# A change to a kernel

A Trainium2 kernel in Tile. Each change is traced through the code before it is run; then its result is given, and at the end why.

## The inputs

From the reference program:

~~~python
D_MODEL = 1024
BATCH = 1
SEQ = 1024
DEPTH = 1
CTX_LEN = 256
GRID_W = 64
D_MIX = D_MODEL
W_A = D_MIX // 4
W_B = D_MIX // 4
W_C = D_MIX // 4
W_D = D_MIX - W_A - W_B - W_C
MLSTM_HEADS = 4
MLSTM_HD = W_A // MLSTM_HEADS
MLSTM_CHUNK = 64
SGU_GROUPS = 4
SGU_GD = W_B // SGU_GROUPS
SGU_CHUNK = 128
CONV_WIDTH = 31
CONV_PAD = CONV_WIDTH // 2
S5_P = 16
S5_GROUPS = W_D // S5_P
S5_N = 64
D_FF = -(-8 * D_MODEL // (3 * 256)) * 256
ALPHA = (2 * DEPTH) ** 0.25
BETA = (8 * DEPTH) ** -0.25
LN_EPS = 1e-5
OFF_B = 4 * W_A + 4 * MLSTM_HEADS
OFF_C = OFF_B + 2 * W_B
OFF_D = OFF_C + 2 * W_C
P_IN = OFF_D + W_D
kernel_name = 'hybrid_parallel_mlstm_sgu_conv_s5_dit'
_first_inputs = setup_inputs
_narrow_inputs = setup_inputs
~~~

## The kernel

This version passes the check below. Parts that the changes do not touch are left out, as marked.

~~~python
import math
from contextlib import ExitStack
import numpy as np
import concourse.bass as bass
import concourse.tile as tile
from concourse import mybir
F32 = mybir.dt.float32
F32R = mybir.dt.float32r
I32 = mybir.dt.int32
AF = mybir.ActivationFunctionType
ALU = mybir.AluOpType
MUL, ADD, SUB, MAX, MIN = ALU.mult, ALU.add, ALU.subtract, ALU.max, ALU.min
# ... lines 13 to 17 left out
class Slices:
    def __init__(self, t):
        self.t, self.o = t, 0
    def __call__(self, shape, rows=128):
        n = 1
        for s in shape:
            n *= s
        x = self.t[0:rows, self.o:self.o + n]
        self.o += n
        assert self.o <= self.t.shape[1]
        if len(shape) == 2:
            x = x.rearrange("p (a b) -> p a b", b=shape[1])
        elif len(shape) == 3:
            x = x.rearrange("p (a b c) -> p a b c", b=shape[1], c=shape[2])
        return x
def exp_acc(e, x, shape, cut):
    v = e.nc.vector
    xs, n, r, p, o = (cut(shape) for _ in range(5))
    b = cut(shape).bitcast(I32)
    v.tensor_scalar(xs, x, -100.0, 100.0, op0=MAX, op1=MIN)
    v.tensor_scalar(n, xs, 1.4426950408889634, MAGIC, op0=MUL, op1=ADD)
# ... lines 39 to 49 left out
def s5_pre(e, pool, a_re, a_im, log_dt, b_re, b_im, c_re, c_im, d_skip):
# ... lines 51 to 59 stand in the diff
    q(rows[:, 1], a_im.rearrange("o d (P i) n -> (o d P) (i n)", i=2))
    q(ld, log_dt.rearrange("o d (P i) -> (o d P) i", i=2))
    q(rows[0:8, 3, 0:32], d_skip.rearrange("o (P x) -> (o P) x", x=32))
    for i, x in enumerate((b_re, b_im)):
        q(Bt[:, i], x.rearrange("o (P i) n p -> (i n) (o P) p", i=2))
# ... lines 65 to 75 stand in the diff
            for h in range(2):
                pe.matmul(pc[gi * 64:(gi + 1) * 64, (ri * 2 + h) * 64:(ri * 2 + h + 1) * 64], lhsT=crow[:, ri, h, :],
                          rhs=eye[:, gi], start=True, stop=True)
    cut = Slices(pool.tile([128, 2080], F32, name="s5Yg", tag="s5Yg"))
# ... lines 80 to 86 left out
    dt, _, _ = exp_acc(e, lam[:, 2, :], [16], cut)
# ... lines 88 to 106 left out
    S.hi8, S.lo8 = t16("s5hi8", True), t16("s5lo8", True)
# ... lines 108 to 111 left out
    v.tensor_scalar(S.hi8, f8, 3072.0, 3072.0, op0=ADD, op1=SUB)
    v.tensor_tensor(S.lo8, f8, S.hi8, op=SUB)
    PS = [128, 16, 9]
    lidx = bc(e.jrow[:, None, 0:9], PS)
    lx, f, n, q1, s1, s2 = (cut([16, 9]) for _ in range(6))
# ... lines 117 to 123 left out
    a.activation(s1, f, AF.Sin, scale=math.pi)
    a.activation(s2, f, AF.Sin, scale=math.pi / 2)
    S.pr, S.pi = pool.tile(PS, F32, name="s5pr"), pool.tile(PS, F32, name="s5pi")
    v.tensor_tensor(q1, s1, s1, op=MUL)
# ... lines 128 to 130 left out
    v.tensor_tensor(S.pi, n, mag, op=MUL)
    v.tensor_scalar(n, q1, -2.0, 1.0, op0=MUL, op1=ADD)
    v.tensor_tensor(S.pr, n, mag, op=MUL)
    S.r8 = t16("s5r8", True)
# ... lines 135 to 151 left out
    v.tensor_tensor(ci, ci, t, op=SUB)
# ... lines 153 to 159 stand in the diff
        v.tensor_tensor(tb, Bt[:, 1], cid, op=MUL)
        v.tensor_tensor(S.Bb[:, d, 0], S.Bb[:, d, 0], tb, op=SUB)
        v.tensor_tensor(S.Bb[:, d, 1], Bt[:, 0], cid, op=MUL)
        v.tensor_tensor(tb, Bt[:, 1], crd, op=MUL)
        v.tensor_tensor(S.Bb[:, d, 1], S.Bb[:, d, 1], tb, op=ADD)
    S.CT = CT
    S.dd = pool.tile([32, 8, 16], F32, name="s5dd")
    v.tensor_tensor(S.dd, bc(dsk[:, :, None], [32, 8, 16]), bc(e.dl16[0:32, None, :], [32, 8, 16]), op=MUL)
    return S
NP = 2
def s5_unit_tables(e, S, u, tp, wp):
# ... lines 171 to 177 left out
    for d in range(2):
# ... lines 179 to 191 left out
        t2 = wp.tile(WS, F32, name="s5tc", tag="s5tc")
# ... lines 193 to 199 stand in the diff
                                 w[:, pp * 2 + x].rearrange("n s p -> n (s p)"), e.ident)
            a.copy(WT[:, pp * 2:pp * 2 + 2, d], ps.rearrange("p (x r n) -> p x r n", x=2, r=2))
# ... lines 202 to 205 left out
        t1, t2 = (wp.tile(VS, F32, name=f"s5t{x}", tag=f"s5t{x}") for x in "ab")
# ... lines 207 to 209 left out
        t1, t2 = (wp.tile(VS, F32, name=f"s5t{x}", tag=f"s5t{x}") for x in "ab")
# ... lines 211 to 214 left out
    BD = wp.tile([128, 4, NP, 32], F32, name="s5BD", tag="s5BD")
    nc.gpsimd.memset(BD, 0.0)
    Bf = S.Bb.rearrange("n d r P p -> n (d r) P p")[:, :, P0:P0 + NP]
    v.tensor_copy(BD[0:64, :, :, 0:16], Bf[0:64])
# ... lines 219 to 225 stand in the diff
                for ri in range(2):
# ... lines 227 to 231 left out
        P2 = slice(pp * 2, pp * 2 + 2)
        a.copy(TT[:, P2, 7:15], pv[:, :, 0])
        a.copy(TT[:, P2, 0:7], pv[:, :, 1, 0:7])
        v.tensor_tensor(TT[:, P2, 7], TT[:, P2, 7], pv[:, :, 1, 7], op=ADD)
# ... lines 236 to 242 stand in the diff
    Ec, Es = (tp.tile([128, 2, NP, 160], F32, name=f"s5E{x}") for x in "cs")
    for d in range(2):
        f, n = Es[:, d], wp.tile([128, NP, 160], F32, name="s5ta", tag="s5ta")
        for P in range(NP):
# ... lines 247 to 253 left out
        a.activation(n, f, AF.Sin, scale=math.pi / 2)
        a.activation(f, f, AF.Sin, scale=math.pi)
# ... lines 256 to 258 left out
        a.activation(n, n, AF.Copy, scale=-4.0, bias=2.0)
        v.tensor_tensor(f, f, n, op=MUL)
    T = Env()
    T.WT, T.V, T.M, T.Ec, T.Es = WT, V, M, Ec, Es
    return T
def s5_unit(e, S, T, u, U, Yg, wp):
# ... lines 265 to 276 stand in the diff
                    pe.matmul(X[gi * 64:(gi + 1) * 64, ri, :], lhsT=T.WT[:, P, d, ri, gi * 64:(gi + 1) * 64],
                              rhs=U(2 * (P0 + P) + gi), start=True, stop=True)
            t1, t2, s = (wp.tile([128, 2, 160], F32, name=f"s5{x}", tag=f"s5{x}") for x in ("r1", "r2", "sc"))
# ... lines 280 to 289 left out
            r8 = bc(S.r8[:, dp:dp + 1], [128, 160])
            for ri in range(2):
# ... lines 292 to 298 stand in the diff
            v.tensor_tensor(o[:, 0], q1[:, 0], q2[:, 1], op=SUB)
            v.tensor_tensor(o[:, 1], q1[:, 1], q2[:, 0], op=ADD)
            SS.append(SD)
        for gi in range(2):
            o = psy[gi][:, P * 128:(P + 1) * 128]
# ... lines 304 to 311 left out
    for gi in range(2):
        for t2 in range(2):
            a.activation(Yg.rearrange("c t (P i q) -> c t P i q", i=2, q=16)[:, t2 * 4:t2 * 4 + 4, P0:P0 + NP, gi, :],
                         psy[gi].rearrange("c (P t q) -> c t P q", t=8, q=16)[:, t2 * 4:t2 * 4 + 4], AF.Gelu_apprx_tanh)
def s5_out(e, Yg, y0, yT, gw, gb, wp):
# ... lines 317 to 334 stand in the diff
HO = (0, 2, 1, 3)
# ... lines 336 to 353 left out
def mlstm_gates(e, Gk, page, kp):
    nc = e.nc
    v, a, pe = nc.vector, nc.scalar, nc.tensor
    G = Env()
    N = 104
    cut = Slices(page)
    Gt = cut([2, 2, 40]).rearrange("p a b (c d) -> p a b c d", c=4)
    pv = Gk.rearrange("p c (d k h) -> p k d h c", d=2, k=2)
    for k in range(2):
# ... lines 363 to 369 stand in the diff
                      rhs=e.ident, start=True, stop=True)
    IF = cut([2, 128])
# ... lines 372 to 375 left out
    I, F = IF[0:N, 0], IF[0:N, 1]
    t, b, av, A, lf = (cut([128], N) for _ in range(5))
    a.activation(t, F, AF.Abs)
    a.activation(t, t, AF.Exp, scale=-1.0)
# ... lines 380 to 382 left out
    v.tensor_tensor(av, I, b, op=SUB)
    v.tensor_tensor_scan(A, bc(e.zero[0:N, 0:1], [N, 128]), av, NEG, op0=ADD, op1=MAX)
# ... lines 385 to 391 stand in the diff
    be, gm, m, mp, em = (rr[:, i] for i in range(5))
# ... lines 393 to 395 left out
    v.tensor_tensor(mp, be, rst, op=ADD)
    v.tensor_tensor_scan(m, mp, gm, NEG, op0=ADD, op1=MAX)
    v.tensor_tensor(mp[:, 1:N], m[:, 0:N - 1], rst[:, 1:N], op=ADD)
    v.memset(mp[:, 0:1], NEG)
    v.tensor_tensor(em, be, m, op=SUB)
# ... lines 401 to 412 stand in the diff
        q = slice(h * 64, h * 64 + 64)
        for d in range(2):
            v.tensor_copy(G.dec[q, :, d, :],
                          ps[q, d * 64:d * 64 + 40].rearrange("p (r h c) -> p r h c", r=2, h=2)[:, :, h, :])
    v.tensor_scalar(A, A, col[:, 1:2], None, op0=MAX)
    Q = cut([3, 128])
    nc.gpsimd.memset(Q, 0.0)
    hl = kp.tile([128, 4, 128], F32R, name="mhl", tag="mD", bufs=2)
# ... lines 421 to 425 left out
    G.AL, G.R = [], []
    for d in range(2):
# ... lines 428 to 436 left out
        for x, (s1, s2) in enumerate(((hi, nh), (lo, nl))):
# ... lines 438 to 440 left out
            src = src if d == 0 else src[:, ::-1]
# ... lines 442 to 448 stand in the diff
    for d in range(2):
        a.activation(G.TW[:, :, d], ps[:, 0:3 * N].rearrange("p (i n) -> p i n", i=3)[:, :, d * 64:d * 64 + 40], AF.Exp)
    return G
def mlstm_states(e, G, kxc, vxc, kT, vx, C, wp):
# ... lines 453 to 455 left out
    def delta(ps, d, i, k, vv):
        ke = wp.tile([128, 4, 64], F32, name="mke", bufs=2)
        v.tensor_tensor(ke, k.rearrange("p (h k) -> p h k", h=4),
                        bc(G.TW[:, 0, d].rearrange("p (h c) -> p h c", h=4)[:, :, i:i + 1], [128, 4, 64]), op=MUL)
        for h in range(4):
# ... lines 461 to 467 stand in the diff
    for i in range(2):
        ps = bank()
        for d in range(2):
# ... lines 471 to 473 left out
                v.tensor_copy(C0[:, :, d], ps[:, :, d])
# ... lines 475 to 481 stand in the diff
        if c < 7:
            delta(ps, 0, 2 + c, kps[:, 0:256], vx[:, c])
            step(C[:, c + 1, :, 0], C[:, c, :, 0], 0, 2 + c, ps[:, :, 0])
        if c:
            delta(ps, 1, 9 - c, kps[:, 0:256], vx[:, c])
            a.copy(C[:, c - 1, :, 1], ps[:, :, 1])
    for c in range(7, 0, -1):
        o = C[:, c - 1, :, 1]
        step(o, C[:, c, :, 1], 1, 9 - c, o)
    G.C = C
def mlstm_chunk(e, G, c, qT, kT, vx, hb, wp):
# ... lines 493 to 505 stand in the diff
            pe.matmul(I[hh][:, r * 130:(r + 1) * 130], lhsT=qT[q, r, tk],
                      rhs=G.C[q, c, r].rearrange("p d x -> p (d x)"), start=True, stop=True)
    for d in range(2):
        i = 2 + c if d == 0 else 9 - c
        wi = G.TW[:, 1, d].rearrange("p (r h c) -> p r h c", r=2, h=2)
        for hh in range(2):
            v.tensor_tensor(tmp[:, d, hh * 2:hh * 2 + 2], I[hh][:, 0:260].rearrange("p (r d x) -> p r d x", r=2, d=2)[:, :, d],
# ... lines 513 to 519 stand in the diff
                  start=False, stop=False)
        pe.matmul(ps, lhsT=G.AL[d][0:104], rhs=bc(e.sel2[0:104, i * 4:i * 4 + 4, None], [104, 4, 128]),
                  start=False, stop=True)
        D = wp.tile([128, 4, 128], F32, name="mD", tag="mD", bufs=2)
        a.activation(D.rearrange("p h t -> p (h t)"), ps, AF.Exp)
# ... lines 525 to 531 stand in the diff
    r = wp.tile([128, 2, 2, 2], F32, name="mr")
    for d in range(2):
        i = 2 + c if d == 0 else 9 - c
        dn = tmp[:, d, :, 64].rearrange("p (h r) -> p h r", h=2)
        g = G.TW[:, 2, d].rearrange("p (r h c) -> p h r c", r=2, h=2)[:, :, :, i]
# ... lines 537 to 544 left out
def mlstm_norm(e, hb, sq, c0, nw, sig, yT, wp, NC=4):
    nc = e.nc
    v, a, pe = nc.vector, nc.scalar, nc.tensor
    K = NC * 4
    X = hb.rearrange("p c h d -> p (c h) d")
    mu = wp.tile([128, K], F32, name="mmu")
    v.tensor_reduce(mu, X, axis=mybir.AxisListType.X, op=ADD)
    v.tensor_scalar(mu, mu, 1.0 / 64, None, op0=MUL)
    v.tensor_tensor(X, X, bc(mu[:, :, None], [128, K, 64]), op=SUB)
    a.activation(sq, X, AF.Square)
    v.tensor_reduce(mu, sq, axis=mybir.AxisListType.X, op=ADD)
    v.tensor_scalar(mu, mu, 1.0 / 64, 1e-5, op0=MUL, op1=ADD)
    a.activation(mu, mu, AF.Sqrt)
# ... lines 558 to 575 stand in the diff
    for j in range(2):
        v.scalar_tensor_tensor(B[:, j], ps[:, j * 128:(j + 1) * 128], lnb[:, j:j + 1], bsb[:, j], op0=MUL, op1=ADD)
    return wsT, B
def ln_stats(e, srcs, wp, tag, n):
    v = e.nc.vector
    st = wp.tile([128, len(srcs), 6], F32, name=f"{tag}st")
# ... lines 582 to 589 left out
def sgu_norm(e, gv, c0, wp):
    mv = ln_stats(e, [gv[:, c0 + i] for i in range(4)], wp, "g", 256)
# ... lines 592 to 607 stand in the diff
        v.tensor_tensor(yT[:, j, tk], t.rearrange("p c t -> p (c t)"), yT[:, j, tk], op=MUL)
def conv_taps(e, ap, j, wc, bcol, acc):
    v = e.nc.vector
    v.tensor_scalar(acc, ap[:, :, 0:64], wc[:, j, 0:1], bcol[:, j:j + 1], op0=MUL, op1=ADD)
    for k in range(1, 31):
# ... lines 613 to 627 stand in the diff
    for j in range(2):
        a.activation(y[:, j, q * 256:(q + 1) * 256], ps[:, j * 256:(j + 1) * 256], AF.Silu,
                     scale=lnw[:, j:j + 1], bias=lnb[:, j:j + 1])
D = 1024
DFF = 2816
# ... lines 633 to 643 left out
def body(tc, A, out):
# ... lines 645 to 647 left out
    e.nc, e.tc = nc, tc
# ... lines 649 to 663 stand in the diff
                return gp.dma_start(o, i, allow_slow_non_contiguous=True)
# ... lines 665 to 667 left out
        crow = cp.tile([16, 128], F32, name="crow")
# ... lines 669 to 681 left out
        vec = (("b1", "b_mod", 0, 16), ("b2", "b_mod", 16, 24), ("mnw", "mlstm_norm_w", 0, 2), ("glw", "sgu_ln_w", 0, 2),
               ("glb", "sgu_ln_b", 0, 2), ("cb", "conv_b", 0, 2), ("clw", "conv_ln_w", 0, 2), ("clb", "conv_ln_b", 0, 2),
               ("gb", "s5_glu_b", 0, 2), ("l1w", "ln1_w", 0, 8), ("l1b", "ln1_b", 0, 8))
# ... lines 685 to 691 stand in the diff
        for n, src, k0, nk in vec:
# ... lines 693 to 699 stand in the diff
        wm = A["w_mod"][0]
        mx = tc.alloc_tile_pool(name="mx", bufs=1, side="right")
        s5 = tc.alloc_tile_pool(name="s5", bufs=1)
        S = s5_pre(e, s5, *[A["s5_" + n] for n in ("a_re", "a_im", "log_dt", "b_re", "b_im", "c_re", "c_im", "d")])
        modc = cp.tile([128, 16, 2], F32, name="modc")
# ... lines 705 to 711 stand in the diff
                    k = kk * 2 + i
                    ld(w[:, i], wm[k * 128:(k + 1) * 128, 0:2 * D].rearrange("p (a c) -> p a c", a=2)[:, :, cg * 512:(cg + 1) * 512])
                for i in range(2):
# ... lines 715 to 721 stand in the diff
                for x in range(4):
# ... lines 723 to 735 left out
        cx = mx.tile([128, 2, D], F32, name="vx", tag="vx")
        ld(cx, A["ctx"][0].rearrange("(i p) d -> p i d", p=128))
        xs = []
        for i in range(4):
            if i == 1:
                mod_cols(1)
# ... lines 742 to 751 stand in the diff
        def h_tile(half, k):
# ... lines 753 to 759 stand in the diff
        for kh in range(2):
            for k in range(kh * 4, kh * 4 + 4):
                hc_tile(k)
        for half in range(2):
# ... lines 764 to 766 left out
        def wtile(srcs, nk, width, scale=None, pool_tag=None):
            raw = sg.tile([128, nk, width], F32, name="raw", tag="raw")
            o = 0
            for s in srcs:
                w = s.shape[-1]
                ld(raw[:, :, o:o + w], s.rearrange("(k p) w -> p k w", p=128))
                o += w
            hl = pool_tag([128, 2, nk, width], F32R) if pool_tag else \
                sg.tile([128, 2, nk, width], F32R, name="whl", tag="whl")
            if scale is not None:
                v.tensor_tensor(raw, raw, scale, op=MUL)
            with tc.high_priority():
                a.copy(hl[:, 0], raw)
                v.tensor_tensor(hl[:, 1], raw, hl[:, 0].bitcast(F32), op=SUB)
            return hl
        win = A["w_in"][0]
        def projT(W, halves, Hx, cps=None, mm=None, ks=range(8)):
            ps = {h: (mm or ps_mm)() for h in halves}
            cpt = ps_mm() if cps is not None else None
            for i, k in enumerate(ks):
                for n, (wi, hi) in enumerate(PASSES):
                    f = dict(start=(i == 0 and n == 0), stop=(i == 7 and n == 2))
                    for h in halves:
                        pe.matmul(ps[h], lhsT=W[:, wi, k, :], rhs=Hx[hi][h][k // 4][:, k % 4, :], **f)
                    if cps is not None:
                        pe.matmul(cpt[:, 0:256], lhsT=W[:, wi, k, :], rhs=cps[hi][:, k, :], **f)
            return ps, cpt
# ... lines 794 to 803 left out
        Gk = cp.tile([128, 10, 16], F32, name="Gk")
# ... lines 805 to 815 left out
        def mod_acc(acc, wt, c0):
            n = acc.shape[-1]
            for k in range(8):
                w = wt()
                ld(w, wm[k * 128:(k + 1) * 128, c0:c0 + n])
                if k:
                    v.scalar_tensor_tensor(acc, w, ccol[:, k:k + 1], acc, op0=MUL, op1=ADD)
                else:
                    v.tensor_scalar(acc, w, ccol[:, k:k + 1], None, op0=MUL)
        m2c = cp.tile([128, 24], F32, name="m2c")
        def mod_late(pool):
# ... lines 827 to 833 stand in the diff
        Wk = [wtile([win[kw(kh), 256:512]], 4, 256) for kh in range(2)]
        for j in range(2):
            ps = ps_mm()
# ... lines 837 to 846 left out
        for b in range(2):
            W = wtile([win[:, 2064 + b * 128:2064 + (b + 1) * 128]], 8, 128)
# ... lines 849 to 860 left out
        Yg = s5.tile([128, 8, 256], F32, name="s5Yg", tag="s5Yg")
        NU = 8 // NP
        T = T0
        for u in range(NU):
            s5_unit(e, S, T, u, Ug, Yg, s5)
            if u < NU - 1:
# ... lines 867 to 873 stand in the diff
        gp.memset(ap, 0.0)
        for j in range(2):
            ps, _ = projT(wtile([win[:, 1552 + j * 128:1552 + (j + 1) * 128]], 8, 128), (0, 1), H)
            for h in range(2):
                a.copy(ap[:, j, h * 8:h * 8 + 8, 15:79], ps[h].rearrange("p (r t) -> p r t", t=64))
            ps, _ = projT(wtile([win[:, 1808 + j * 128:1808 + (j + 1) * 128]], 8, 128), (0, 1), H)
            for h in range(2):
                th = e.tmp([128, 512], "hs").rearrange("p (r t) -> p r t", t=64)
                w_ = ap[:, j, h * 8:h * 8 + 8, 15:79]
# ... lines 883 to 892 stand in the diff
        vx = mx.tile([128, 8, 4, 65], F32, name="vx", tag="vx")
        Wv = wvg()
        for j in range(8):
            ps = ps_mm()
            projK(Wv, lat(j), ps[:, 0:272])
            evac_vg(ps, vx[:, j], 2 + j)
        def latT(o, n0, func, **kw_):
            for b in range(2):
                ps, _ = projT(wtile([win[:, n0 + b * 128:n0 + (b + 1) * 128]], 8, 128), (0, 1), H)
# ... lines 902 to 905 left out
        pg2 = st.enter_context(tc.tile_pool(name="pages2", bufs=4, reuse_waits="tile"))
        page2 = lambda shape, dt=F32: pg2.tile(shape, dt, name="pg2", tag="pg2")
        mp = tc.alloc_tile_pool(name="mixers", bufs=1, side="right", reuse_waits="tile")
        cr = mp.tile([128, 434], F32R, name="cr")
        v.tensor_copy(cr[:, 0:128], e.ident)
# ... lines 911 to 918 stand in the diff
        gv = page2([128, 8, 256])
        Wb = [wtile([win[kw(kh), 1296:1552]], 4, 256) for kh in range(2)]
        for j2 in range(4):
            ps = ps_mm()
            for i in range(2):
# ... lines 924 to 930 stand in the diff
            gp.dma_start(bsb[(g % 2) * 64:(g % 2) * 64 + 64, g // 2, :], A["sgu_b"][0, g:g + 1, :].to_broadcast([64, 128]))
# ... lines 932 to 938 stand in the diff
            for c in range(hf * 4, hf * 4 + 4):
                if c % 2 == 0:
# ... lines 941 to 953 stand in the diff
        v.scalar_tensor_tensor(s2, sc2, 1.0, col["l1w"], op0=ADD, op1=MUL)
        v.scalar_tensor_tensor(b2, sc2, 1.0, col["l1b"], op0=ADD, op1=MUL)
        v.tensor_tensor(b2, b2, sh2, op=ADD)
        def layer_norm(r, st6, dst):
# ... lines 958 to 963 left out
# ... lines 964 to 973 stand in the diff
                for n, i0 in ((("d", 2), ("c", 0)) if kk else (("b", 2), ("a", 0))):
                    src = y[n][:, :, half * 512:(half + 1) * 512]
# ... lines 976 to 999 stand in the diff
                for c in range(2):
                    v.bn_stats(st6[:, c], xn[:, c * 512:(c + 1) * 512])
                layer_norm(xn, st6, xn)
# ... lines 1003 to 1014 stand in the diff
            ld(ab[:, 0], A["ln1_w"].to_broadcast([128, D]))
            ld(ab[:, 1], A["ln1_b"].to_broadcast([128, D]))
            v.tensor_scalar(ab, ab, ALPHA, None, op0=MUL)
            g2 = page3([128, D])
            mod_acc(g2, lambda: e.tmp([128, D], "raw"), 5 * D)
# ... lines 1020 to 1026 stand in the diff
                a.copy(g2[:, j * 512:(j + 1) * 512], pss[j])
            for t in range(4):
                for i in range(2):
                    v.tensor_tensor(XN[t][:, i], XN[t][:, i], ab[:, 0], op=MUL)
                    v.tensor_tensor(XN[t][:, i], XN[t][:, i], ab[:, 1], op=ADD)
            parts = [range(0, 4), range(4, 8), range(8, 12), range(12, 16), range(16, 19), range(19, 22)]
            def w2tile(part, cq, pool_tag=None):
                n = len(part)
                cs_ = slice(cq * 256, (cq + 1) * 256)
                return wtile([w2[part[0] * 128:(part[0] + n) * 128, cs_]], n, 256,
                             scale=bc(g2[:, None, cs_], [128, n, 256]), pool_tag=pool_tag)
# ... lines 1038 to 1051 stand in the diff
                        a.copy(g[:, 0, t_], sl[h])
                        v.tensor_tensor(g[:, 1, t_], sl[h], g[:, 0, t_].bitcast(F32), op=SUB)
# ... lines 1054 to 1060 left out
                if pi < len(parts) - 1:
# ... lines 1062 to 1068 stand in the diff
                            v.tensor_tensor(y_, y_, ps, op=ADD)
                else:
                    Ws = [w2tile(part, cq, page) for cq in range(4)]
                    l2 = page3([128, 2, D])
                    ld(l2[:, 0], A["ln2_w"].to_broadcast([128, D]))
                    ld(l2[:, 1], A["ln2_b"].to_broadcast([128, D]))
                    for t in range(8):
# ... lines 1076 to 1082 stand in the diff
                            v.tensor_tensor(r[:, cs_], r[:, cs_], ps, op=ADD)
# ... lines 1084 to 1092 left out
_OUTS = [((1, 1024, 1024), 'float32')]
def kernel(**inputs):
# ... lines 1095 to 1103 left out
    shape, dtype = _OUTS[0]
# ... lines 1105 to 1109 left out
~~~

## The check

Each version is built for the chip and then run in the instruction-level simulator with its race detector on. The run must end, and the outputs must be finite and agree with the reference within bounds. A version can fail by a data race, a semaphore race, a deadlock, NaN or inf, wrong values, a read of memory that it has not written, or a refusal by the build. The simulator fills memory that was never written with NaN and refuses most reads of bytes that still belong to an earlier tile. Tile gives a tile its slot at its first write; tiles of one tag take their slots in the order in which the code first writes them, while other ready work may be reordered; a deadlock over slots is found when the kernel is built. The race detector takes semaphore waits and drains, with what follows from them, as order. Queue order serves between TensorE's matmuls and transposes, except in the row-tile case below; on another engine it does not order a compute instruction's write after an earlier compute instruction's read, whatever the distance. It also counts as data races, when nothing orders them, two engines on one PSUM bank and 32-partition quadrant, reads included; two matmuls from different row tiles of one tiling mode into one bank and quadrant; and two Pool instructions in which different Q7 cores both read or both write the same 16 partitions, the cores being counted from each operand's start partition. A wait on an engine's compute instruction covers its earlier compute instructions. Most reads of SBUF or PSUM bytes last written under another tensor's name are refused, padding included.

## Change 1, to the kernel above

~~~diff
--- before.py
+++ after.py
@@ -51,9 +51,9 @@
     nc = e.nc
     v, a, pe = nc.vector, nc.scalar, nc.tensor
     S = Env()
-    rows = e.tmp([16, 4, 128], "hs")
+    rows = pool.tile([16, 4, 128], F32, name="s5rows", tag="s5M", bufs=2)
     ld = pool.tile([16, 2], F32, name="s5ld")
-    crow = e.tmp([128, 2, 2, 64], "hs")
+    crow = pool.tile([128, 2, 2, 64], F32, name="s5crow", tag="s5M", bufs=2)
     Bt = pool.tile([128, 2, 8, 16], F32, name="s5Bt", tag="s5BD")
     q = nc.scalar.dma_start
     q(rows[:, 0], a_re.rearrange("o d (P i) n -> (o d P) (i n)", i=2))
@@ -65,11 +65,11 @@
     for i, x in enumerate((c_re, c_im)):
         q(crow[:, i], x.rearrange("o (h g) q n -> (g q) (o h) n", h=2))
     v.tensor_copy(rows[:, 2].rearrange("p (i n) -> p i n", i=2), bc(ld[:, :, None], [16, 2, 64]))
-    ps = e.ps_ax()
+    ps = e.ps("b")
     for i in range(3):
         pe.transpose(ps[:, i * 16:(i + 1) * 16], rows[:, i], e.ident[0:16, 0:16])
     pe.transpose(ps[0:32, 48:56], rows[0:8, 3, 0:32], e.ident[0:8, 0:8])
-    pc = e.ps_ax()
+    pc = e.ps("b")
     eye = e.ident.rearrange("p (P i q) -> p i P q", i=2, q=16)
     for gi in range(2):
         for ri in range(2):
@@ -153,7 +153,7 @@
     v.tensor_tensor(ci, ci, dn, op=MUL)
     S.Bb = pool.tile([128, 2, 2, 8, 16], F32, name="s5Bb")
     BS = [128, 8, 16]
-    tb = Slices(e.tmp([128, 128], "hs"))([8, 16])
+    tb = pool.tile([128, 8, 16], F32, name="s5tb", tag="s5TT")
     for d in range(2):
         crd, cid = bc(cr[:, d * 8:d * 8 + 8, None], BS), bc(ci[:, d * 8:d * 8 + 8, None], BS)
         v.tensor_tensor(S.Bb[:, d, 0], Bt[:, 0], crd, op=MUL)
@@ -193,7 +193,7 @@
         v.tensor_tensor(t2, piw, Br, op=MUL)
         v.tensor_tensor(wi, wi, t2, op=ADD)
         for pp in range(NP // 2):
-            ps = e.ps_ax()
+            ps = e.ps("b")
             for x in range(2):
                 for ri, w in enumerate((wr, wi)):
                     pe.transpose(ps[:, (x * 2 + ri) * 128:(x * 2 + ri + 1) * 128],
@@ -219,7 +219,7 @@
     v.tensor_copy(BD[64:128, :, :, 16:32], Bf[64:128])
     TT = wp.tile([32, NP, 15, 16], F32, name="s5TT", tag="s5TT")
     for pp in range(NP // 2):
-        ps = e.ps_ax()
+        ps = e.ps("b")
         for x in range(2):
             P = pp * 2 + x
             for d in range(2):
@@ -236,7 +236,7 @@
         v.tensor_tensor(TT[:, P2, 7], TT[:, P2, 7], S.dd[:, P0 + pp * 2:P0 + pp * 2 + 2], op=ADD)
     dr = e.dram.tile([32, NP, 240], F32, name="s5dr")
     e.dma(dr, TT.rearrange("p P l q -> p P (l q)"))
-    M = tp.tile([128, NP, 2, 128], F32, name="s5M", bufs=2)
+    M = tp.tile([128, NP, 2, 128], F32, name="s5M", tag="s5M", bufs=2)
     for s in range(8):
         for gi in range(2):
             e.dma(M[s * 16:(s + 1) * 16, :, gi, :], dr[gi * 16:(gi + 1) * 16, :, (7 - s) * 16:(7 - s) * 16 + 128])
@@ -265,12 +265,12 @@
     nc = e.nc
     v, a, pe = nc.vector, nc.scalar, nc.tensor
     P0 = u * NP
-    psy = [e.ps_ax()[:, 0:NP * 128] for _ in range(2)]
+    psy = [e.ps("a")[:, 0:NP * 128] for _ in range(2)]
     for P in range(NP):
         SS = []
         for d in range(2):
             dp = d * 8 + P0 + P
-            ps = e.ps_ax()
+            ps = e.ps("b")
             X = ps[:, 0:320].rearrange("p (r c) -> p r c", r=2)
             for gi in range(2):
                 for ri in range(2):
@@ -292,7 +292,7 @@
                 v.tensor_tensor_scan(t1[:, ri], r8, s[:, ri], 0.0, op0=MUL, op1=ADD)
             w = slice(31, 159)
             SD = wp.tile([128, 2, 128], F32, name=f"s5S{d}", tag=f"s5S{d}")
-            q1, q2 = (wp.tile([128, 2, 128], F32, name=f"s5{x}", tag=f"s5{x}") for x in ("q1", "q2"))
+            q1, q2 = (wp.tile([128, 2, 128], F32, name=f"s5{x}", tag=f"s5{x}") for x in ("r2", "sc"))
             v.tensor_tensor(q1, t1[:, :, w], bc(Ec[:, :, w], [128, 2, 128]), op=MUL)
             v.tensor_tensor(q2, t1[:, :, w], bc(Es[:, :, w], [128, 2, 128]), op=MUL)
             o = SD if d == 0 else SD[:, :, ::-1]
@@ -317,18 +317,18 @@
     a, v, pe = e.nc.scalar, e.nc.vector, e.nc.tensor
     for h in range(2):
         for t4 in range(2):
-            ps = e.ps_ax()
+            ps = e.ps("b")
             for t in range(4):
                 pe.transpose(ps[:, t * 128:(t + 1) * 128], Yg[:, t4 * 4 + t, h * 128:(h + 1) * 128], e.ident)
             o = y0[h].rearrange("p (c t) -> p t c", t=8)[:, t4 * 4:t4 * 4 + 4]
             a.copy(o, ps.rearrange("p (t c) -> p t c", t=4))
     for m in range(2):
         for half in range(2):
-            ps = e.ps_ax()
+            ps = e.ps("b")
             for k in range(2):
                 pe.matmul(ps, lhsT=gw[:, k, m * 128:(m + 1) * 128], rhs=y0[k][:, half * 512:(half + 1) * 512],
                           start=(k == 0), stop=(k == 1))
-            sg = e.tmp([128, 512], "hs")
+            sg = wp.tile([128, 512], F32, name="s5sg", tag="s5M", bufs=2)
             a.activation(sg, ps, AF.Sigmoid, bias=gb[:, m:m + 1])
             v.tensor_tensor(yT[:, m, half * 512:(half + 1) * 512], y0[m][:, half * 512:(half + 1) * 512], sg, op=MUL)
 NEG = -1.0e30
@@ -363,7 +363,7 @@
         v.tensor_copy(Gt[:, k, 0], pv[:, k, 0])
         v.tensor_copy(Gt[:, k, 1, :, 0:2], pv[:, k, 1, :, 1::-1])
         v.tensor_copy(Gt[:, k, 1, :, 2:10], pv[:, k, 1, :, 9:1:-1])
-    ps = e.ps_ax()
+    ps = e.ps("b")
     for k in range(2):
         for d in range(2):
             pe.matmul(ps[d * 64:d * 64 + 40, k * 128:(k + 1) * 128], lhsT=Gt[:, k, d].rearrange("p h c -> p (h c)"),
@@ -385,7 +385,7 @@
     cc = cut([2], N)
     v.tensor_copy(cc[:, 0:1], b[:, 127:128])
     v.tensor_copy(cc[:, 1:2], A[:, 127:128])
-    ps = e.ps_ax()
+    ps = e.ps("b")
     for i in range(2):
         pe.transpose(ps[0:1, i * 128:i * 128 + N], cc[:, i:i + 1], e.ident[0:N, 0:N])
     rr = cut([5, N], 1)
@@ -401,12 +401,12 @@
     dr = t[0:1, 0:N]
     v.tensor_tensor(dr, em, mp, op=ADD)
     a.activation(dr, dr, AF.Exp)
-    ps = e.ps_ax()
+    ps = e.ps("b")
     pe.matmul(ps[0:N, 0:1], lhsT=em, rhs=e.one[0:1, 0:1], start=True, stop=True)
     pe.matmul(ps[0:N, 1:2], lhsT=mp, rhs=e.one[0:1, 0:1], start=True, stop=True)
     col = cut([2], N)
     v.tensor_copy(col, ps[0:N, 0:2])
-    ps = e.ps_ax()
+    ps = e.ps("b")
     pe.matmul(ps[:, 0:N], lhsT=bc(e.one[0:1, 0:1], [1, 128]), rhs=dr, start=True, stop=True)
     G.dec = kp.tile([128, 2, 2, 10], F32, name="mdec")
     for h in range(2):
@@ -442,7 +442,7 @@
             v.tensor_tensor(RR[o], bc(src[:, None, :], [40, 4, 128]), bc(e.dl4[q, :, None], [40, 4, 128]), op=MUL)
         G.AL.append(AL)
         G.R.append(RR)
-    ps = e.ps_ax()
+    ps = e.ps("b")
     for i in range(3):
         pe.transpose(ps[:, i * N:(i + 1) * N], Q[0:N, i], e.ident[0:N, 0:N])
     G.TW = kp.tile([128, 3, 2, 40], F32, name="mTW")
@@ -461,7 +461,7 @@
             hh = h % 2
             pe.matmul(ps[hh * 64:hh * 64 + 64, h // 2, d, :], lhsT=ke[:, h, :], rhs=vv[:, h, :], start=True, stop=True)
     def bank():
-        return e.ps_ax()[:, 0:260].rearrange("p (r d x) -> p r d x", r=2, d=2)
+        return e.ps("b")[:, 0:260].rearrange("p (r d x) -> p r d x", r=2, d=2)
     def step(o, prev, d, i, add):
         for r in range(2):
             v.scalar_tensor_tensor(o[:, r], prev[:, r], G.dec[:, r, d, i:i + 1], add[:, r], op0=MUL, op1=ADD)
@@ -475,7 +475,7 @@
             else:
                 step(C[:, 7 * d, :, d], C0[:, :, d], d, i, ps[:, :, d])
     for c in range(8):
-        kps = e.ps_ax()
+        kps = e.ps("b")
         for b in range(2):
             pe.transpose(kps[:, b * 128:(b + 1) * 128], kT[:, b, c * 128:(c + 1) * 128], e.ident)
         ps = bank()
@@ -493,13 +493,13 @@
     nc = e.nc
     v, a, pe = nc.vector, nc.scalar, nc.tensor
     tk = slice(c * 128, (c + 1) * 128)
-    S = [e.ps_ax() for _ in range(2)]
+    S = [e.ps("a") for _ in range(2)]
     for r in range(2):
         for hh in range(2):
             q = slice(hh * 64, hh * 64 + 64)
             pe.matmul(S[hh][:, r * 128:(r + 1) * 128], lhsT=kT[q, r, tk], rhs=qT[q, r, tk], start=True, stop=True)
     tmp = wp.tile([128, 2, 4, 65], F32, name="mtmp")
-    I = [e.ps_ax() for _ in range(2)]
+    I = [e.ps("b") for _ in range(2)]
     for r in range(2):
         for hh in range(2):
             q = slice(hh * 64, hh * 64 + 64)
@@ -513,7 +513,7 @@
                             bc(wi[:, :, hh, i:i + 1], [128, 2, 65]), op=MUL)
     for d in range(2):
         i = 2 + c if d == 0 else 9 - c
-        ps = e.ps_ax()
+        ps = e.ps("b")
         m = e.mask[:, d, None, :]
         pe.matmul(ps, lhsT=e.identr, rhs=bc(m, [128, 4, 128]), start=True, stop=False)
         pe.matmul(ps, lhsT=bc(e.sel1[0:104, i:i + 1], [104, 128]), rhs=G.R[d][0:104].rearrange("p h t -> p (h t)"),
@@ -525,7 +525,7 @@
         for hh in range(2):
             P = D[:, hh * 2:hh * 2 + 2]
             v.tensor_tensor(P, S[hh][:, 0:256].rearrange("p (r t) -> p r t", r=2), P, op=MUL)
-        ps = e.ps_ax()
+        ps = e.ps("b")
         for x, h in enumerate(HO):
             pe.matmul(ps[:, x * 65:(x + 1) * 65], lhsT=D[:, x], rhs=vx[:, h, :], start=True, stop=True)
         v.tensor_tensor(tmp[:, d], tmp[:, d], ps[:, 0:260].rearrange("p (h x) -> p h x", h=4), op=ADD)
@@ -558,18 +558,18 @@
     v.reciprocal(mu, mu)
     v.tensor_tensor(X, X, bc(mu[:, :, None], [128, K, 64]), op=MUL)
     for r in range(2):
-        ps = e.ps_ax()
+        ps = e.ps("b")
         for c in range(NC):
             pe.transpose(ps[:, c * 128:(c + 1) * 128], hb[:, c, 2 * r:2 * r + 2].rearrange("p h d -> p (h d)"), e.ident)
         tk = slice(c0 * 128, (c0 + NC) * 128)
         v.scalar_tensor_tensor(yT[:, r, tk], ps[:, 0:NC * 128], nw[:, r:r + 1], sig[:, r, tk], op0=MUL, op1=MUL)
 def sgu_consts(e, wsl, lnb, bsb, wsT, B):
     v, a, pe = e.nc.vector, e.nc.scalar, e.nc.tensor
-    ps = e.ps_ax()
+    ps = e.ps("c")
     for g in range(4):
         pe.transpose(ps[:, g * 128:(g + 1) * 128], wsl[:, g, :], e.ident)
     a.copy(wsT.rearrange("p g t -> p (g t)"), ps)
-    ps = e.ps_ax()
+    ps = e.ps("c")
     for g in range(4):
         pe.matmul(ps[(g % 2) * 64:(g % 2) * 64 + 64, (g // 2) * 128:(g // 2 + 1) * 128],
                   lhsT=bc(e.one, [128, 64]), rhs=wsT[:, g, :], start=True, stop=True)
@@ -592,16 +592,16 @@
     for i in range(4):
         g = gv[:, c0 + i]
         e.nc.vector.tensor_scalar(g, g, mv[:, i, 0:1], mv[:, i, 1:2], op0=SUB, op1=MUL)
-def sgu_mix(e, vn, h, wsT, B, lnw, yT):
+def sgu_mix(e, vn, h, wsT, B, lnw, yT, wp):
     v, pe = e.nc.vector, e.nc.tensor
     for j in range(2):
-        ps = e.ps_ax()
+        ps = e.ps("c")
         for c in range(4):
             for x in range(2):
                 g = 2 * j + x
                 pe.matmul(ps[x * 64:x * 64 + 64, c * 128:(c + 1) * 128], lhsT=vn[:, h * 4 + c, g * 64:(g + 1) * 64],
                           rhs=wsT[:, g, :], start=True, stop=True)
-        t = e.tmp([128, 4, 128], "hs")
+        t = wp.tile([128, 4, 128], F32, name="gwl", tag="gwl")
         v.scalar_tensor_tensor(t, ps.rearrange("p (c t) -> p c t", c=4), lnw[:, j:j + 1],
                                bc(B[:, j, None, :], [128, 4, 128]), op0=MUL, op1=ADD)
         tk = slice(h * 512, (h + 1) * 512)
@@ -613,15 +613,15 @@
         v.scalar_tensor_tensor(acc, ap[:, :, k:k + 64], wc[:, j, k:k + 1], acc, op0=MUL, op1=ADD)
 def conv_norm(e, y, q, lnw, lnb, wp):
     v, a, pe = e.nc.vector, e.nc.scalar, e.nc.tensor
-    ps = e.ps_ax()
+    ps = e.ps("c")
     for i in range(2):
         for j in range(2):
             pe.transpose(ps[:, (i * 2 + j) * 128:(i * 2 + j + 1) * 128], y[:, j, (q * 2 + i) * 128:(q * 2 + i + 1) * 128], e.ident)
     mv = ln_stats(e, [ps[:, i * 256:(i + 1) * 256] for i in range(2)], wp, "c", 256)
-    xn = e.tmp([128, 2, 256], "hs")
+    xn = wp.tile([128, 2, 256], F32, name="cacc", tag="cacc")
     for i in range(2):
         v.tensor_scalar(xn[:, i], ps[:, i * 256:(i + 1) * 256], mv[:, i, 0:1], mv[:, i, 1:2], op0=SUB, op1=MUL)
-    ps = e.ps_ax()
+    ps = e.ps("c")
     for j in range(2):
         for i in range(2):
             pe.transpose(ps[:, (j * 2 + i) * 128:(j * 2 + i + 1) * 128], xn[:, i, j * 128:(j + 1) * 128], e.ident)
@@ -649,15 +649,15 @@
     st = ExitStack()
     with st:
         cp = st.enter_context(tc.tile_pool(name="const", bufs=1))
-        pg = st.enter_context(tc.tile_pool(name="pages", bufs=10))
+        pg = st.enter_context(tc.tile_pool(name="pages", bufs=9))
         sg = st.enter_context(tc.tile_pool(name="stage", bufs=2))
-        mmp = st.enter_context(tc.tile_pool(name="mm", bufs=3, space=bass.MemoryType.PSUM))
-        axp = st.enter_context(tc.tile_pool(name="ax", bufs=5, space=bass.MemoryType.PSUM))
+        pp = st.enter_context(tc.tile_pool(name="psum", bufs=1, space=bass.MemoryType.PSUM))
         e.dram = st.enter_context(tc.tile_pool(name="dram", bufs=2, space=bass.MemoryType.DRAM))
-        e.ps_ax = lambda: axp.tile([128, 512], F32, name="ax", tag="ax")
-        ps_mm = lambda: mmp.tile([128, 512], F32, name="mm", tag="mm")
+        banks = {"mm": 3, "a": 2, "b": 2, "c": 1}
+        e.ps = lambda tag: pp.tile([128, 512], F32, name=tag, tag=tag, bufs=banks[tag])
+        ps_mm = lambda: e.ps("mm")
         page = lambda shape, dt=F32: pg.tile(shape, dt, name="pg", tag="pg")
-        e.tmp = lambda shape, n: sg.tile(shape, F32, name=n, tag=n, bufs=3 if n == "hs" else 2)
+        e.tmp = lambda shape, n: sg.tile(shape, F32, name=n, tag=n)
         ld = nc.sync.dma_start
         def e_dma(o, i, slow=False):
             if slow:
@@ -685,7 +685,7 @@
         vrow = cp.tile([72, 128], F32, name="vrow")
         vcol = cp.tile([128, 72], F32, name="vcol")
         gp.memset(vrow, 0.0)
-        ps = e.ps_ax()
+        ps = e.ps("b")
         pe.transpose(ps[:, 0:16], crow, e.ident[0:16, 0:16])
         a.activation(ccol, ps[:, 0:16], AF.Silu)
         col, o = {}, 0
@@ -693,7 +693,7 @@
             nc.scalar.dma_start(vrow[o:o + nk], A[src].rearrange("o (k p) -> (o k) p", p=128)[k0:k0 + nk])
             col[n] = vcol[:, o:o + nk]
             o += nk
-        ps = e.ps_ax()
+        ps = e.ps("b")
         pe.transpose(ps[:, 0:72], vrow, e.ident[0:72, 0:72])
         a.copy(vcol, ps[:, 0:72])
         cs = ccol.rearrange("p (s k) -> p k s", s=2)
@@ -705,7 +705,7 @@
         mc = modc.rearrange("p (a j) s -> p a j s", a=2)
         b1 = col["b1"].rearrange("p (a j) -> p a j", a=2)
         def mod_cols(cg):
-            pm = [e.ps_ax() for _ in range(2)]
+            pm = [e.ps("a") for _ in range(2)]
             for kk in range(4):
                 w = page([128, 2, 2, 512])
                 for i in range(2):
@@ -715,7 +715,7 @@
                     k = kk * 2 + i
                     for j in range(2):
                         pe.matmul(pm[j][0:2], lhsT=cs[:, k, :], rhs=w[:, i, j], start=(k == 0), stop=(k == 7))
-            ps = e.ps_ax()
+            ps = e.ps("b")
             for j in range(2):
                 mrow = e.tmp([128, 512], "hs")
                 (a.copy if j else v.tensor_copy)(mrow[0:2], pm[j][0:2])
@@ -742,10 +742,10 @@
             x = page([128, 2, D]) if i else mx.tile([128, 2, D], F32, name="ap", tag="ap")
             ld(x, A["x"][0, i * 256:(i + 1) * 256].rearrange("(i p) d -> p i d", p=128))
             xs.append(x)
-        hc = [page([128, 8, 256], F32R) for _ in range(2)]
+        hc = [page([128, 8, 256], F32R), mx.tile([128, 8, 256], F32R, name="yd", tag="yd")]
         H = [[[None, None], [None, None]] for _ in range(2)]
         def hc_tile(k):
-            ps = e.ps_ax()
+            ps = ps_mm()
             for i in range(2):
                 pe.transpose(ps[:, i * 128:(i + 1) * 128], cx[:, i, k * 128:(k + 1) * 128], e.ident)
             split_mod(ps[:, 0:256], modc[:, 8 + k, 1:2], modc[:, k, 1:2], hc[0][:, k], hc[1][:, k])
@@ -753,7 +753,7 @@
             if k % 4 == 0:
                 for hl in range(2):
                     H[hl][half][k // 4] = page([128, 4, 512], F32R)
-            ps = e.ps_ax()
+            ps = ps_mm()
             for i in range(4):
                 pe.transpose(ps[:, i * 128:(i + 1) * 128], xs[half * 2 + i // 2][:, i % 2, k * 128:(k + 1) * 128], e.ident)
             split_mod(ps, modc[:, 8 + k, 0:1], modc[:, k, 0:1], H[0][half][k // 4][:, k % 4], H[1][half][k // 4][:, k % 4])
@@ -827,7 +827,7 @@
             for i in range(6):
                 acc = pool.tile([128, 512], F32, name="macc")
                 mod_acc(acc, lambda: pool.tile([128, 512], F32, name="mw", bufs=2), (4 + i) * 512)
-                ps = e.ps_ax()
+                ps = e.ps("c")
                 for j in range(4):
                     pe.matmul(ps[:, j:j + 1], lhsT=acc[:, j * 128:(j + 1) * 128], rhs=e.one, start=True, stop=True)
                 v.tensor_tensor(m2c[:, i * 4:i * 4 + 4], ps[:, 0:4], col["b2"][:, i * 4:i * 4 + 4], op=ADD)
@@ -867,7 +867,7 @@
                 T = s5_unit_tables(e, S, u + 1, s5, s5)
         gw = s5.tile([128, 2, 256], F32, name="s5gw", tag="s5TT")
         gp.dma_start(gw, A["s5_glu_w"][0].rearrange("(k p) m -> p k m", p=128))
-        y["d"] = page([128, 2, 1024])
+        y["d"] = mx.tile([128, 2, 1024], F32, name="yd", tag="yd")
         s5_out(e, Yg, [s5.tile([128, 1024], F32, name="s5U", bufs=2) for _ in range(2)], y["d"], gw, col["gb"], s5)
         s5.release()
         ap = mx.tile([128, 2, 16, 94], F32, name="ap", tag="ap")
@@ -883,10 +883,10 @@
                 with tc.high_priority():
                     a.activation(th, ps[h].rearrange("p (r t) -> p r t", t=64), AF.Tanh, scale=0.5)
                     v.scalar_tensor_tensor(w_, th, 1.0, w_, op0=ADD, op1=MUL)
-        wcr = e.tmp([31, 256], "hs")
+        wcr = mx.tile([31, 256], F32, name="wcr", tag="cacc")
         wc = mx.tile([128, 2, 31], F32, name="wc")
         gp.dma_start(wcr, A["conv_w"][0])
-        ps = e.ps_ax()
+        ps = e.ps("c")
         for j in range(2):
             pe.transpose(ps[:, j * 31:(j + 1) * 31], wcr[:, j * 128:(j + 1) * 128], e.ident[0:31, 0:31])
         v.tensor_scalar(wc, ps[:, 0:62].rearrange("p (j k) -> p j k", j=2), 0.5, None, op0=MUL)
@@ -911,8 +911,8 @@
         v.tensor_copy(cr[:, 128:434], cst[:, off["sel1"].start:off["maskb"].stop])
         e.identr, e.sel1, e.sel2 = cr[:, 0:128], cr[:, 128:138], cr[:, 138:178]
         e.mask = cr[:, 178:434].rearrange("p (d t) -> p d t", d=2)
-        G = mlstm_gates(e, Gk, page2([128, 2048]), mp)
-        C = mp.tile([128, 8, 2, 2, 65], F32, name="mC")
+        G = mlstm_gates(e, Gk, mp.tile([128, 2080], F32, name="mC", tag="mC"), mp)
+        C = mp.tile([128, 8, 2, 2, 65], F32, name="mC", tag="mC")
         mlstm_states(e, G, kxc, vxc, kT, vx, C, mp)
         qT = latT(page2([128, 2, 1024]), 0, AF.Copy)
         y["b"] = latT(page2([128, 2, 1024]), 1040, AF.Gelu_apprx_tanh)
@@ -924,7 +924,7 @@
                 projK(Wb, lat(j2 * 2 + i), ps[:, i * 256:(i + 1) * 256])
             a.activation(gv[:, j2 * 2:j2 * 2 + 2].rearrange("p i x -> p (i x)"), ps, AF.Gelu_apprx_tanh)
         y["a"] = latT(page2([128, 2, 1024]), 768, AF.Sigmoid)
-        wsl = mp.tile([128, 4, 128], F32, name="gwl")
+        wsl = mp.tile([128, 4, 128], F32, name="gwl", tag="gwl")
         bsb = mp.tile([128, 2, 128], F32, name="gbs")
         gp.dma_start(wsl, A["sgu_w"][0].rearrange("g t s -> t g s"))
         for g in range(4):
@@ -932,7 +932,7 @@
         wsT, B = sgu_consts(e, wsl, col["glb"], bsb, mp.tile([128, 4, 128], F32, name="gw"), mp.tile([128, 2, 128], F32, name="gb"))
         for hf in range(2):
             sgu_norm(e, gv, hf * 4, mp)
-            sgu_mix(e, gv, hf, wsT, B, col["glw"], y["b"])
+            sgu_mix(e, gv, hf, wsT, B, col["glw"], y["b"], mp)
         y["c"] = ap.rearrange("p j r t -> p j (r t)")[:, :, 0:D]
         hb = None
         for hf in range(2):
@@ -941,13 +941,13 @@
                     hb = mp.tile([128, 2, 4, 64], F32, name="mhb")
                 mlstm_chunk(e, G, c, qT, kT, vx[:, c], hb[:, c % 2], mp)
                 if c % 2:
-                    mlstm_norm(e, hb, e.tmp([128, 8, 64], "hs"), c - 1, col["mnw"], y["a"], y["a"], mp, NC=2)
+                    mlstm_norm(e, hb, mp.tile([128, 8, 64], F32, name="msq", tag="mD", bufs=2), c - 1, col["mnw"], y["a"], y["a"], mp, NC=2)
             for j in range(2):
-                acc = e.tmp([128, 8, 64], "hs")
+                acc = mx.tile([128, 8, 64], F32, name="cacc", tag="cacc")
                 conv_taps(e, ap[:, j, hf * 8:hf * 8 + 8], j, wc, col["cb"], acc)
                 a.copy(y["c"][:, j, hf * 512:(hf + 1) * 512], acc.rearrange("p r t -> p (r t)"))
             for q in range(hf * 2, hf * 2 + 2):
-                conv_norm(e, y["c"], q, col["clw"], col["clb"], mp)
+                conv_norm(e, y["c"], q, col["clw"], col["clb"], mx)
         mp.release()
         s2, b2 = (cp.tile([128, 8], F32, name=n) for n in ("s2", "b2"))
         g1, sh2, sc2 = (m2c[:, i * 8:(i + 1) * 8] for i in range(3))
@@ -964,10 +964,9 @@
             a.activation(dst, r, AF.Identity, scale=mv[:, 1:2], bias=mv[:, 0:1])
         XN = []
         H2 = [[[None, None], [None, None]] for _ in range(2)]
-        page3 = None
+        Y = [[[None, None], [None, None]] for _ in range(2)]
         wo = A["w_out"][0]
-        for half in range(2):
-            Y = [[[None, None], [None, None]] for _ in range(2)]
+        def out_proj(half):
             for kk in (1, 0):
                 for hl in range(2):
                     Y[hl][half][kk] = page([128, 4, 512], F32R)
@@ -976,24 +975,27 @@
                     hi, lo = (Y[hl][half][kk][:, i0:i0 + 2] for hl in range(2))
                     a.copy(hi, src)
                     v.tensor_tensor(lo, src, hi.bitcast(F32), op=SUB)
-            if half:
-                mx.release()
-                pg3 = st.enter_context(tc.tile_pool(name="pages3", bufs=6, side="right", reuse_waits="tile"))
-                page3 = lambda shape, dt=F32: pg3.tile(shape, dt, name="pg3", tag="pg3")
             for i in range(2):
                 XN.append((page2, page, page2, page2)[half * 2 + i]([128, 2, D]))
                 ld(XN[-1], A["x"][0, half * 512 + i * 256:half * 512 + (i + 1) * 256].rearrange("(i p) d -> p i d", p=128))
-            for j in range(8):
-                ps, _ = projT(wtile([wo[:, j * 128:(j + 1) * 128]], 8, 128), (half,), Y, ks=(6, 7, 2, 3, 4, 5, 0, 1))
-                t_ = e.tmp([128, 512], "hs")
-                a.activation(t_, ps[half], AF.Identity, scale=g1[:, j:j + 1])
-                pt = e.ps_ax()
+            def back(j, t_):
+                pt = ps_mm()
                 for i in range(4):
                     pe.transpose(pt[:, i * 128:(i + 1) * 128], t_[:, i * 128:(i + 1) * 128], e.ident)
                 for i in range(2):
                     x_ = XN[half * 2 + i][:, :, j * 128:(j + 1) * 128]
                     v.scalar_tensor_tensor(x_, x_, ALPHA, pt[:, i * 256:(i + 1) * 256].rearrange("p (i c) -> p i c", i=2),
                                            op0=MUL, op1=ADD)
+            last = None
+            for j in range(8):
+                ps, _ = projT(wtile([wo[:, j * 128:(j + 1) * 128]], 8, 128), (half,), Y, ks=(6, 7, 2, 3, 4, 5, 0, 1))
+                t_ = e.tmp([128, 512], "hs")
+                a.activation(t_, ps[half], AF.Identity, scale=g1[:, j:j + 1])
+                if last:
+                    back(*last)
+                last = (j, t_)
+            back(*last)
+        def ln1(half, new):
             for t in range(half * 4, half * 4 + 4):
                 xn = XN[t // 2][:, t % 2]
                 st6 = sg.tile([128, 2, 6], F32, name="l1s", tag="l1s")
@@ -1003,12 +1005,19 @@
             for k in range(8):
                 if k % 4 == 0:
                     for hl in range(2):
-                        H2[hl][half][k // 4] = (page3 if page3 else page)([128, 4, 512], F32R)
-                ps = e.ps_ax()
+                        H2[hl][half][k // 4] = new([128, 4, 512], F32R)
+                ps = e.ps("ab"[k % 2])
                 for i in range(4):
                     tt = half * 4 + i
                     pe.transpose(ps[:, i * 128:(i + 1) * 128], XN[tt // 2][:, tt % 2, k * 128:(k + 1) * 128], e.ident)
                 split_mod(ps, s2[:, k:k + 1], b2[:, k:k + 1], H2[0][half][k // 4][:, k % 4], H2[1][half][k // 4][:, k % 4])
+        out_proj(0)
+        out_proj(1)
+        ln1(0, page)
+        mx.release()
+        pg3 = st.enter_context(tc.tile_pool(name="pages3", bufs=7, side="right", reuse_waits="tile"))
+        page3 = lambda shape, dt=F32: pg3.tile(shape, dt, name="pg3", tag="pg3")
+        ln1(1, page3)
         w1, w2 = A["w_ffn_in"][0], A["w_ffn_out"][0]
         if True:
             ab = page2([128, 2, D])
@@ -1020,7 +1029,7 @@
             brow = e.tmp([1, D], "raw")
             ld(brow, A["b_mod"][:, 5 * D:6 * D])
             v.tensor_tensor(g2[0:1], g2[0:1], brow, op=ADD)
-            pss = [e.ps_ax() for _ in range(2)]
+            pss = [e.ps("b") for _ in range(2)]
             for j in range(2):
                 pe.matmul(pss[j], lhsT=bc(e.one, [128, 128]), rhs=g2[:, j * 512:(j + 1) * 512], start=True, stop=True)
             for j in range(2):
@@ -1038,14 +1047,14 @@
             for pi, part in enumerate(parts):
                 gT = []
                 for f in part:
-                    g = (page, page, page, page, page, page2, page3)[f % 7]([128, 2, 1024], F32R)
+                    g = (page, page3, page, page2, page, page3, page)[f % 7]([128, 2, 1024], F32R)
                     pg_, _ = projT(wtile([w1[:, f * 128:(f + 1) * 128]], 8, 128), (0, 1), H2)
                     sl = []
                     for h in range(2):
                         s = e.tmp([128, 512], "hs")
                         a.activation(s, pg_[h], AF.Silu)
                         sl.append(s)
-                    pu, _ = projT(wtile([w1[:, DFF + f * 128:DFF + (f + 1) * 128]], 8, 128), (0, 1), H2, mm=e.ps_ax)
+                    pu, _ = projT(wtile([w1[:, DFF + f * 128:DFF + (f + 1) * 128]], 8, 128), (0, 1), H2, mm=lambda: e.ps("b"))
                     for h in range(2):
                         t_ = slice(h * 512, (h + 1) * 512)
                         v.tensor_tensor(sl[h], pu[h], sl[h], op=MUL)
@@ -1062,7 +1071,7 @@
                     for cq in range(4):
                         W = w2tile(part, cq)
                         for t2 in range(4):
-                            ps = e.ps_ax().rearrange("p (i x) -> p i x", i=2)
+                            ps = e.ps("a").rearrange("p (i x) -> p i x", i=2)
                             for i in range(2):
                                 mm2(ps[:, i], W, t2 * 2 + i)
                             y_ = XN[t2][:, :, cq * 256:(cq + 1) * 256]
@@ -1076,7 +1085,7 @@
                         r = XN[t // 2][:, t % 2]
                         st6 = sg.tile([128, 2, 6], F32, name="l1s", tag="l1s")
                         for c in range(2):
-                            ps = e.ps_ax()
+                            ps = e.ps("a")
                             for q in range(2):
                                 mm2(ps[:, q * 256:(q + 1) * 256], Ws[c * 2 + q], t)
                             cs_ = slice(c * 512, (c + 1) * 512)
~~~

### Trace

1. The hunks, in order.
- `s5_pre`: `rows`, `crow` move to tag `s5M` (2 slots); `tb` moves to tag `s5TT`.
- Every `e.ps_ax()` becomes `e.ps` with tag `a`, `b`, `c` or `mm`.
- `M` names tag `s5M`; `q1`, `q2` reuse tags `s5r2`, `s5sc`; `sg` in `s5_out` moves to `s5M`.
- `sgu_mix` takes `t` from tag `gwl`; `conv_norm` takes `xn` from tag `cacc`.
- `body`: `pages` 10 to 9 slots; PSUM tags `mm` 3, `a` 2, `b` 2, `c` 1; `hs` 3 to 2 slots.
- `hc[1]` and `y["d"]` share tag `yd` in `mx`; `wcr` and `acc` use `cacc`.
- The gates page shares tag `mC` with `C`; `msq` joins tag `mD`.
- The output stage becomes `out_proj`, `back`, `ln1`; `mx.release()` moves later; `pages3` 6 to 7; new rotation of `g`.

2. PSUM total: 3+2+2+1 = 8 banks, and the Trainium skill, "PSUM — Partial Sum Buffer", gives 8 banks per partition. It fits exactly. That page also warns against two row tiles writing one bank: `S[hh]` and `I[hh]` remain one tile per row tile, two live slots each.

3. Does tag `b` ever need three live tiles? In `s5_unit`, `psy` holds both `a` slots while each `X` takes `b` in turn. In `mlstm_chunk`, `S` holds `a`; `I[0]`, `I[1]` are freed by the `tmp` products, which need no further bank; then the `D` bank and the `vx` bank follow singly. In `mlstm_states`, trip c: `kps` and `bank()` are live together, exactly two; `kps` of c+1 waits only on the `delta` products of c. `pss` and `pu` are pairs drained without another `b`. Two slots serve each case.

4. Tag `c`, one slot. `sgu_consts`: the first `ps` is copied to `wsT` before the second is written. `conv_norm`: the first `ps` ends with `v.tensor_scalar(xn[:, i], ps[...])`, and the second reads only `xn`. `mod_late` tiles are read into `m2c` one after another. The chain runs in code order.

5. Tags in `s5`. `s5M`: `rows` slot 0, `crow` slot 1, both read in `s5_pre` into PSUM; `M` of unit 0 follows. The two `b` tiles of `s5_pre`, `ps` and `pc`, are live together; their readers (lines 80 to 86) are left out. `s5TT`: `tb` ends in `s5_pre`, then `TT` four times, then `gw`. `s5r2`/`s5sc`: `q1` needs `t2` finished, `q2` needs `s` finished; `s` is last read by `tensor_tensor_scan(t1[:, ri], r8, s[:, ri], ...)`, and `q1`, `q2` read only `t1`, `Ec`, `Es`. `t1` keeps its own tag, so no cycle forms.

6. Tag `mC`, one slot. `C` is first written by `step(C[:, 7 * d, :, d], ...)`, so the page must be finished. `G.dec`, `G.TW` and `hl` come from `kp`. `AL` and `RR` are made in lines 428 to 436, left out; `e.identr`, `e.sel1`, `e.sel2` are `F32R`. The printed page cuts total 160+256+640+2+520+2+384 = 1964 of 2080 columns, leaving 116, too few for `RR` with 512 columns. So `RR` is not on the page; in the passing 2048-column page 84 remain, less than the 128 of `AL`. Closed.

7. Tags `gwl`, `cacc`, `mD`, `yd`. `wsl` is last read by the transposes in `sgu_consts`; `t` follows. `wcr` ends with its transposes; `acc` is freed by `a.copy(y["c"]...)`; `xn` follows. `msq` lives inside `mlstm_norm` between `D` tiles. `hc[1]` must end before `y["d"]`: the calls that read it (as `cps`, for one) lie in lines left out before `s5_out`; `vxc` and `kxc` are produced above line 860.

8. Tag `pg` at the start, 9 slots. `mod_cols(0)` pages are transient; `mod_cols(1)` precedes `xs[1]`. Live: `xs[1..3]` 3, `hc[0]` 1, half 0 of `H` 4, total 8. Half 1, k=0: `H[0][1][0]` is the ninth; `H[1][1][0]` needs `xs[1]`, last read by half 0, k=7, which precedes. At k=4 two more pages are needed while `xs[2]`, `xs[3]`, `hc[0]` and six `H` pages hold all 9. `xs[2]` and `xs[3]` are freed by their last transposes at k=7, and those need banks: `ps` of k=4 waits for a page, so it holds one.

9. That depends on the bank count. `h_tile` now uses `ps_mm()`, 3 slots. Trips k=4, 5, 6 each write `H[..][1][1]`, which has no slot, so their banks stay held; `split_mod` is left out, but `ps` is its source. If it copies to an `hs` tile first, two `hs` slots absorb at most two trips. Trip k=7 needs a fourth bank. In the passing code the page count was the same in kind: 3+2+6 = 11 exceeds 10? Recount for the passing code: after `xs[1]` frees, `xs[2..3]` 2, `hc` 2, six `H` = 10, full as well. It lived because `ax` had 5 banks: k=4..7 all transposed into four banks, freeing `xs[2]` and `xs[3]`. This resolves the count and shows what the 5 banks carried.

10. The changed version at half 1, k=4: pages 2+1+6 = 9, full. Banks `mm` hold k=4, 5, 6. The transposes of k=7 wait for an `mm` slot, which needs `split_mod` of k=4 to finish reading `ps`, which writes `H[0][1][1]`, which needs a page, which needs k=7's transposes. Can `hc[0]` leave instead? Its readers are projections accumulating in `ps_mm()` tiles written later in code order than k=7's tile, and one freed page serves only one of two. The escape is `split_mod` evacuating `ps` to a temporary: `a.activation` into `hs`, then hi and lo. With that form k=4 frees its bank into `hs` slot 0, k=5 into slot 1, and k=6, k=7 obtain banks; the cycle opens. The body of `split_mod` and the loop order at lines 764 to 766 are left out.

11. Tag `pg` in the output stage. `out_proj(0)`: `Y` 4 plus `XN[1]` = 5; `out_proj(1)`: 4 more = 9. `ln1(0, page)` takes four after `Y` frees. `back(j)` is issued after `t_` of j+1 is written: two `hs` slots, `t_0` freed before `t_2`; `pt` and `ps` alternate in three `mm` slots. `page2`: `XN[0]` and `XN[2]` wait for `gv` and `qT`; `XN[3]` takes a slot freed by the `src` copies preceding it.

12. FFN pages. `pg` holds `XN[1]` and four `H2`: 4 free; `pg2` 1 free after `ab`; `pg3` holds four `H2`, `g2`: 2 free. Part 0, f=0..3: page, page3, page, page2. Part 1: page, page3, page, page (f=7): needs three pages with two free, the third after part 0's `mm2`, which precedes it. Part 5, f=19..21: page3, page, page; `Ws` needs four pages, available once `H2` frees. `l2` takes `page3`.

13. SBUF: `pages` −8 KiB, `hs` −2 KiB, `yd` +8, `cacc` +2 cancel early; at the end `pages3` +8 is offset by `pages` −8. The mixer pool gains 2080×4 − 2080×4 = 0 bytes on `mC`.

14. Weighing. No printed line gives a certain fault. The one possible fault is the slot cycle of step 10, which the build would report as a deadlock; it rests on whether `split_mod` stages through a temporary, as the printed hi/lo splits from SBUF sources (`sl[h]`, `raw`) do. The riskiest new access is `ps = ps_mm()` in `h_tile` at half 1, k=7, closed only by that staging; next is `C` over the gates page, closed by the column count. A pass is expected, with deadlock the alternative.

Verdict before the run: it passes the check (chance of passing: 57 in 100).

### Result

The version deadlocked.

~~~text
DeadlockException: Deadlock detected!
Tile s5BD_1586 (needed by I-1587, InstMemset from kernel.py::216) is waiting for a slot of tag 's5BD' (without tag= or offset=, a tile's tag is its name) of pool 's5' (bufs=1); all of that tag's slots are held by s5BD_1349.
Tile whl_740 (needed by I-741, InstTensorCopy from kernel.py::779) is waiting for a slot of tag 'whl' (without tag= or offset=, a tile's tag is its name) of pool 'stage' (bufs=2); all of that tag's slots are held by whl_677, whl_682.
Tile raw_992 (needed by I-993, InstDMACopy from kernel.py::772) is waiting for a slot of tag 'raw' (without tag= or offset=, a tile's tag is its name) of pool 'stage' (bufs=2); all of that tag's slots are held by raw_737, raw_743.
Tile s5tb_1314 (needed by I-1316, InstTensorTensor from kernel.py::208) is waiting for a slot of tag 's5tb' (without tag= or offset=, a tile's tag is its name) of pool 's5' (bufs=1); all of that tag's slots are held by s5tb_1298.
Tile pg_508 (needed by I-516, InstActivation from kernel.py::732) is waiting for a slot of tag 'pg' (without tag= or offset=, a tile's tag is its name) of pool 'pages' (bufs=9); all of that tag's slots are held by pg_332, pg_334, pg_336, pg_394, pg_395, pg_432, pg_433, pg_470, pg_471.
Tile mm_537 (needed by I-538, InstMatmult from kernel.py::758) is waiting for a slot of tag 'mm' (without tag= or offset=, a tile's tag is its name) of pool 'psum' (bufs=3); all of that tag's slots are held by mm_510, mm_519, mm_528.
Tile s5ta_1313 (needed by I-1315, InstTensorTensor from kernel.py::207) is waiting for a slot of tag 's5ta' (without tag= or offset=, a tile's tag is its name) of pool 's5' (bufs=1); all of that tag's slots are held by s5ta_1297.
Tile s5tc_1330 (needed by I-1331, InstTensorTensor from kernel.py::193) is waiting for a slot of tag 's5tc' (without tag= or offset=, a tile's tag is its name) of pool 's5' (bufs=1); all of that tag's slots are held by s5tc_1325.
[cut]
~~~

## Trying a fix

Step 10 found it: `pg_508`, the page of half 1, k=4, finds all 9 slots held; `mm_510`, `mm_519`, `mm_528` are trips 4 to 6, `mm_537` is trip 7. I-516 writes the page first, so the supposed staging does not help. Four banks are needed.

~~~diff
--- before.py
+++ after.py
@@ -754,5 +754,5 @@
                 for hl in range(2):
                     H[hl][half][k // 4] = page([128, 4, 512], F32R)
-            ps = ps_mm()
+            ps = e.ps("ab"[k % 2])
             for i in range(4):
                 pe.transpose(ps[:, i * 128:(i + 1) * 128], xs[half * 2 + i // 2][:, i % 2, k * 128:(k + 1) * 128], e.ident)
~~~

Trips 4 and 6 take both `a` slots, 5 and 7 both `b` slots, so every transpose of half 1 can finish and `xs[2]` and `xs[3]` give up the two pages wanted. `ln1` alternates the same way. Eight banks and all SBUF totals stay. The earlier users of `a` and `b` finish without these pages. The `s5` waits in the message rest partly on left-out lines, so a second slot cycle, or a later race fault, may be hidden. Chance of passing: 77 in 100.

The patched version passed the check.

The pass confirms that two slots each of `a` and `b` let the transposes finish and the pages free; the version was not run on a chip. It does not confirm "I-516 writes the page first": an I-515 is not shown, and `split_mod` is left out, so that was an inference. The patch cures the cycle. It gives up the change's use of `mm` in `h_tile` and keeps the rest of the change.

## Why change 1 failed

The check's description gives the rule: a tile gets its slot at its first write, and a cycle over slots is reported when the kernel is built. At half 1, k=4, `xs[2]` and `xs[3]` can be freed only if the transposes that read them last find banks while earlier banks still wait for pages.

Before the change the page tag was just as full at this point, 2+2+6 = 10, but the five `ax` slots carried the four trips that finish reading the inputs.

On a chip. The build stops while the instructions are being ordered, so no program exists and nothing reaches a chip.

The trace in hindsight. Step 10 built the exact cycle, and its counts hold. It then opened the cycle with a guess: "The escape is `split_mod` evacuating `ps` to a temporary". Step 14 rested the pass on it, calling the access "closed only by that staging".

The support offered was the splits of `sl[h]` and `raw`. Those sources are already in SBUF and say nothing about how `split_mod` releases a bank. The printed call passes `ps` together with both `H` pages, and step 9 had already shown that the five `ax` banks carried this spot. Setting this aside with "No printed line gives a certain fault" gave an unseen escape more weight than a counted cycle.

The message shows the bank of k=4 still held while its page waits, so no staging had freed it. The patched version passed with only the banks of `h_tile` changed, so no second fault was hidden, and the waits on the `s5` tags, `whl` and `raw` went with the first.

To carry over. When a change cuts the PSUM slots of a loop that fills pages, or the free pages that the loop finds, count live pages at the trip where new pages are first written, and check that enough banks remain to reach the last read of the inputs that must free them. A cycle counted from printed lines stands unless a printed line opens it.
